# A change to a kernel

A Trainium2 kernel in raw Bass. Each change is traced through the code before it is run; then its result is given, and at the end why.

## The inputs

From the reference program:

~~~python
D_MODEL = 1024
BATCH = 1
SEQ = 256
DEPTH = 1
HG_HEADS = 4
HG_HEAD_K = 128
HG_HEAD_V = 128
HG_KEY = HG_HEADS * HG_HEAD_K
HG_VAL = HG_HEADS * HG_HEAD_V
GLA_HEADS = 4
GLA_HEAD_K = 64
GLA_HEAD_V = 128
GLA_KEY = GLA_HEADS * GLA_HEAD_K
GLA_VAL = GLA_HEADS * GLA_HEAD_V
GLA_GATE_RANK = 16
GLA_GATE_NORMALIZER = 16.0
MIX_WIDTH = HG_VAL + GLA_VAL
IN_SPLITS = (HG_KEY, HG_KEY, HG_VAL, HG_VAL, GLA_KEY, GLA_KEY, GLA_VAL, GLA_GATE_RANK, GLA_VAL)
IN_WIDTH = sum(IN_SPLITS)
CHUNK = 64
PEER_HEADS = 8
PEER_N_KEYS = 128
PEER_N_EXPERTS = PEER_N_KEYS * PEER_N_KEYS
PEER_QUERY_DIM = 256
PEER_HALF = PEER_QUERY_DIM // 2
PEER_TOPK = 16
PEER_BLOCK = 128
EPS = 1e-6
N_BRANCH = 4
BRANCH_W = D_MODEL // 2
DN_HEADS = 4
DN_DK = BRANCH_W // DN_HEADS
DN_DV = BRANCH_W // DN_HEADS
DN_CHUNK = 64
CONV_W = 4
GM_GROUPS = 4
GM_CH = BRANCH_W // GM_GROUPS
GM_CHUNK = 128
SW_HEADS = 8
SW_KV_HEADS = 2
SW_HD = BRANCH_W // SW_HEADS
SW_WINDOW = 128
SW_BLOCK = 128
MEM_LEN = 256
def setup_inputs(seed=0):
    out = dict(first_inputs(seed))
    for name, value in second_inputs(seed + 1).items():
        if name != "x":
            out[name + "_2"] = value
    return out
def setup_inputs(seed=0):
    import zlib
    import numpy as np
    out = dict(_drawn_inputs(seed))
    spreads = {}
    factors = {'hg_lower_logits': 4.292,
     'hg_norm_g': 3.03,
     'gla_norm_g': 2.877,
     'norm_mem_2': 6.334,
     'sinks_2': 120.897,
     'dn_norm_2': 4.532,
     'gm_norm_2': 8.0,
     'spatial_b_2': 5.462,
     'norm2_g': 2.878}
    for name, (base, spread) in spreads.items():
        noise = np.random.default_rng([zlib.crc32(name.encode()), seed]).standard_normal(out[name].shape)
        drawn = base * np.exp(spread * noise) if base else spread * noise
        out[name] = __import__('jax').numpy.asarray(drawn.astype(out[name].dtype))
    for name, factor in factors.items():
        out[name] = (out[name] * factor).astype(out[name].dtype)
    return out
~~~

## The kernel

This version passes the check below. Parts that the changes do not touch are left out, as marked.

~~~python
import concourse.bass as bass
from concourse import mybir
from contextlib import ExitStack
F32 = mybir.dt.float32
F32R = mybir.dt.float32r
U32 = mybir.dt.uint32
I32 = mybir.dt.int32
U8 = mybir.dt.uint8
ALU = mybir.AluOpType
ACT = mybir.ActivationFunctionType
AX = mybir.AxisListType
P = 128
D = 1024
T = 256
NT = T // P
KC = D // P
HALF = KC // 2
EPS = 1e-6
TILE = 512
RING = 3
# ... lines 21 to 27 left out
PH = 8
HP = 2 * PH
NKEY = 128
# ... lines 31 to 86 left out
def build(nc, t, out):
    ctx = ExitStack()
    with ctx:
        def sb(name, shape, dt=F32):
            return ctx.enter_context(nc.sbuf_tensor(name, shape, dt))
        def sem(name):
            return ctx.enter_context(nc.semaphore(name))
# ... lines 94 to 97 left out
        ident = sb("ident", [P, P])
# ... lines 99 to 103 left out
        cols = sb("cols", [P, 94])
# ... lines 105 to 109 left out
        big, ring, actT, past_actT = lease(("big", [P, NKEY * T], F32), ("ring", [P, RING, KC * TILE], F32), ("actT", [P, KC, T], F32), ("past_actT", [P, KC * T], F32))
# ... lines 111 to 115 left out
        ps = ctx.enter_context(nc.psum_tensor("ps", [P, 8, TILE], F32))
        C_N1, C_N2, C_PRE, C_MEM, C_LOG, C_BG, C_CONV, C_SB = 0, 8, 16, 24, 32, 40, 42, 90
# ... lines 118 to 152 left out
        esum = take_small(NT, PH)
        einv = take_small(NT, PH)
# ... lines 155 to 169 left out
        memT = take1(KC, T)
# ... lines 171 to 173 left out
        mixT = take1(KC, T)
        sqtmp = take1(NT, D)
# ... lines 176 to 182 left out
        mk_rest = [mixT[:, c] for c in range(KC)]
        mkv_new = sqtmp
        x0_then_norm_f_loaded = sem("x0_then_norm_f_loaded")
        params_loaded = sem("params_loaded")
        cols_then_mem_loaded = sem("cols_then_mem_loaded")
# ... lines 188 to 198 left out
        scaled_done = sem("scaled_done")
        transposed = sem("transposed")
        actT_done = [sem("actT_by_act"), sem("actT_by_dve")]
        group_done = sem("group_done")
        group_out = sem("group_out")
# ... lines 204 to 210 left out
        masks_then_pool_rows_done = sem("masks_then_pool_rows_done")
        lvl_exponent = sem("lvl_exponent")
        lvl_decay = sem("lvl_decay")
        lvl_scaled = sem("lvl_scaled")
# ... lines 215 to 222 stand in the diff
        wout_done = sem("wout_done")
        h_done = sem("h_done")
        sub_done = sem("sub_done")
        sub_out = sem("sub_out")
        gain_loaded_then_used = sem("gain_loaded_then_used")
# ... lines 228 to 241 left out
        piece_no = {name: k for k, name in enumerate(pieces)}
        loaded_pieces = [name for name in pieces if name[:2] != "up"]
        load_no = {name: k for k, name in enumerate(loaded_pieces)}
# ... lines 245 to 263 left out
        def wq_view(i):
            return ring_half[i % WQ_HOMES].rearrange("p (c n) -> p c n", c=KC)
        def mv_view(c):
            return ring_half[c // HALF].rearrange("p (c n) -> p c n", c=HALF)[:, c % HALF]
        groups1 = ["hq0", "hq1", "hf0", "hf1", "gqk0", "gqk1", "glow", "hi0", "hi1", "gv0", "gv1",
                   "hgate0", "hgate1", "ggate0", "ggate1",
                   "mk0", "wq00", "wq01", "wq10", "wq11", "wq20", "wq21", "wq30", "wq31", "mk1", "mv0", "mv1"]
        group_no = {g: i for i, g in enumerate(groups1)}
        mem_bank = {"mk0": 3, "mk1": 3, "mv0": 3, "mv1": 3}
        def gbank(g):
            if g in mem_bank:
                return mem_bank[g]
            return int(g[3]) if g[:2] == "wq" else group_no[g] % 4
        def query_used(i):
            return group_done, group_no["wq00"] + i + 1
        takeP = arena(big[:], NKEY * T)
        scaled_p = takeP(NT, D)
        qT = takeP(2 * QT_HOMES, T)
        takeP(HP * T - 2 * QT_HOMES * T)
        def query_T(i):
            return qT[:, 2 * (i % QT_HOMES):2 * (i % QT_HOMES) + 2]
        ssb = takeP(NT, HP, NKEY)
# ... lines 286 to 291 left out
        best = takeP(NT, PH, TOP)
# ... lines 293 to 307 left out
        gain_row = cross.rearrange("p h i -> p (h i)")
# ... lines 309 to 336 left out
        wq_loaded = [*query_then_mv_loaded, *tile_loaded]
        def wq_loads(i):
            return 16 * (i // WQ_HOMES + 1 + (loads_p[i - 3] if i in (3, 4) else 0))
# ... lines 340 to 355 left out
        keysT = mixed.rearrange("p n (a m) -> p (n a) m", m=NKEY)
        hn_ps = [ps[:, 6:8, :].rearrange("p b n -> p (b n)"), ps[:, 0:2, :].rearrange("p b n -> p (b n)")]
# ... lines 358 to 544 left out
        def _(sp):
# ... lines 546 to 559 left out
            for k in range(1, NP1):
                load_piece(k)
                if loaded_pieces[k] == "wo01":
                    sp.wait_ge(cum_done, 2 * NF)
                    sp.dma_start(gF, w_mem[:, 0:NF, 0:T]).then_inc(cols_then_mem_loaded, 16)
                    sp.dma_start(index_work.rearrange("p (c a) b -> p c (a b)", c=2), w_mem[:, NF:KC, 0:T]).then_inc(cols_then_mem_loaded, 16)
                if loaded_pieces[k] == "hgate0":
                    sp.dma_start(memtok, t["mem_2"].rearrange("b (n p) d -> p (b n) d", p=P)).then_inc(cols_then_mem_loaded, 16)
            sp.wait_ge(transposed, 8)
            sp.wait_ge(cols_then_mem_loaded, 64)
            sp.dma_start(gain_row, t["norm2_row"].partition_broadcast(P)).then_inc(gain_loaded_then_used, 16)
            sp.dma_start(keysT.rearrange("p a n -> p (a n)"), t["sub_keys_t"]).then_inc(cols_then_mem_loaded, 16)
            sp.wait_ge(piece_lo, NP1)
            for i in range(PH):
                if i == 2:
                    sp.wait_ge(wout_done, 4)
                elif i >= WQ_HOMES:
                    sp.wait_ge(*query_used(i - WQ_HOMES))
                src = t["peer_w_q"][:, i * T:(i + 1) * T].rearrange("(c p) n -> p c n", p=P)
                sp.dma_start(wq_view(i), src).then_inc(wq_loaded[i % WQ_HOMES], 16)
            sp.wait_ge(v_done, batch_of(rows_in["mixT"][0]) + 1)
            sp.wait_ge(cols_then_mem_loaded, 80)
            sp.dma_start(mixT, w_mem[:, :, T:2 * T]).then_inc(cols_then_mem_loaded, 16)
            for k in range(2):
                sp.wait_ge(*query_used(WQ_HOMES + k))
                sp.dma_start(ring_half[k].rearrange("p (c n) -> p c n", c=HALF), w_mem[:, HALF * k:HALF * (k + 1), TILE:2 * TILE]).then_inc(query_then_mv_loaded[k], 16)
            sp.wait_ge(group_out, group_no["mv1"] + 1)
            sp.dma_start(t["mkv_keep"], mkv_new.rearrange("p a n -> p (a n)")).then_inc(hq0a_then_mkv_moved, 16)
            sp.wait_ge(gain_loaded_then_used, 17)
# ... lines 589 to 618 left out
        def _(pool):
# ... lines 620 to 627 left out
            pool.memset(ident[:], 0.0).then_inc(pool_step, 1)
# ... lines 629 to 632 left out
            pool.affine_select(out=ident[:], in_=ident[:], compare_op=ALU.not_equal, fill=1.0, base=0,
# ... lines 634 to 659 left out
            for n in range(NT):
                pool.wait_ge(osum_done, n + 1)
                rsqrt(rstd_o[:, n], mean_o[:, n], sumsq_o[:, n], P, mhalf[:, 0:HEADS1]).then_inc(orstd_done, 1)
            for n in range(NT):
                pool.wait_ge(sumsq_done, 5 + n)
# ... lines 665 to 671 stand in the diff
                pool.wait_ge(hg_then_mean_done, 2 * n + 2)
                pool.tensor_tensor(rstd_x[:, one], mean_x[:, one], mhalf[:, 0:1], ALU.pow).then_inc(rstd_done, 1)
            for k in range(ROWS):
                n, s = k // SLOTS, k % SLOTS
                if k == PICKS * (UNITS - 2):
# ... lines 677 to 681 left out
                if earlier:
                    pool.wait_ge(v_done, batch_of(earlier[-1]) + 1)
                    if name == "mixT" and len(earlier) == 1:
                        pool.wait_ge(group_done, group_no["mk1"] + 1)
# ... lines 686 to 706 left out
        def _(act):
# ... lines 708 to 712 left out
            act.dma_start(cols[:], t["cols"]).then_inc(cols_then_mem_loaded, 16)
# ... lines 714 to 716 left out
            for n, loaded in enumerate((x0_then_norm_f_loaded, x1_then_out_stored)):
                act.wait_ge(loaded, 16)
                act.activation(sqtmp[:, n], resid[:, n], ACT.Square, accum_out=sumsq[:, n:n + 1]).then_inc(sumsq_done, 1)
            def copy_out_T(n_before, dst, gcol=None, first=4):
                for c in (2, 3, 6, 7):
                    act.wait_ge(transposed, n_before + c // 2 + 1)
                    src = ps[:, 4 + c // 2, (c % 2) * T:(c % 2 + 1) * T]
                    if gcol is None:
                        ins = act.activation(dst[:, c], src, ACT.Copy)
                    else:
                        ins = act.activation(dst[:, c], src, ACT.Copy, scale=cols[:, gcol + c:gcol + c + 1])
                    ins.then_inc(actT_done[0], 1)
            def copy_hi_T(n_before, gcol, chunks=range(KC)):
                for c in chunks:
                    act.wait_ge(transposed, n_before + c // 2 + 1)
                    src = ps[:, 4 + c // 2, (c % 2) * T:(c % 2 + 1) * T]
                    act.activation(xh[:, c], src, ACT.Copy, scale=cols[:, gcol + c:gcol + c + 1]).then_inc(actT_done[0], 1)
            def copy_hi_tiles(n_before, *names):
                for n in range(NT):
                    for half in range(2):
                        act.wait_ge(transposed, n_before + 2 * n + half + 1)
                        act.activation(xh[:, 4 * half:4 * half + 4, n * P:(n + 1) * P], ps[:, 4 + 2 * n + half, :].rearrange("p (c t) -> p c t", c=4), ACT.Copy).then_inc(actT_done[0], 1)
# ... lines 739 to 741 left out
            def piece_split_hi(name):
# ... lines 743 to 751 left out
                act.activation(part_of(hi2, name), raw_piece(name), ACT.Copy).then_inc(piece_hi, 1)
# ... lines 753 to 755 left out
            act.activation(hi2[:, 0, 0:D], raw2[:, 0, 0:D], ACT.Copy).then_inc(hq0a_then_dnq0a_hi, 1)
            act.wait_ge(cols_then_mem_loaded, 16)
            copy_hi_T(0, C_N1, range(HALF))
            act.wait_ge(tile_loaded[0], 16)
            act.activation(hi2[:, 0, D:2 * D], raw2[:, 0, D:2 * D], ACT.Copy).then_inc(piece_hi, 1)
            copy_hi_T(0, C_N1, range(HALF, KC))
# ... lines 762 to 764 left out
            def from_group(g):
                act.wait_ge(group_done, group_no[g] + 1)
                return ps[:, gbank(g), :]
            def out_group(g, dst, func, **kw):
                act.activation(dst, from_group(g), func, **kw).then_inc(group_out, 1)
# ... lines 770 to 777 left out
            out_group("gqk0", feat(qF[:, 4:6]), ACT.Copy, scale=GLA_SCALE)
            split_2nd_after("gqk0")
            out_group("gqk1", feat(kF[:, 4:6]), ACT.Copy)
            split_2nd_after("gqk1")
            act.wait_ge(group_done, group_no["glow"] + 1)
            act.activation(glowT[0:RANK], ps[0:RANK, gbank("glow"), 0:T], ACT.Copy).then_inc(group_out, 1)
# ... lines 784 to 787 left out
            for a in range(2):
                act.activation(zg[:, a], ps[:, 7, a * T:(a + 1) * T], ACT.Identity,
                               bias=cols[:, C_BG + a:C_BG + a + 1]).then_inc(act_step, 1)
# ... lines 791 to 793 left out
            link(act.activation(feat(zabs), feat(zabs), ACT.Exp, scale=-1.0))
            act.activation(feat(zabs), feat(zabs), ACT.Ln, bias=1.0).then_inc(softplus_done, 1)
            split_2nd_after("hi0")
            for a in range(NT):
                out_group(f"hi{a}", vtok[:, a, 0:TILE], ACT.Copy)
# ... lines 799 to 804 left out
            for a in range(NT):
                out_group(f"gv{a}", vtok[:, a, TILE:D], ACT.Copy)
            split_2nd_after("gv1")
            for l in range(1, LEVELS):
                level_decay(l)
                if l == 3:
                    act.wait_ge(cols_then_mem_loaded, 32)
                    for n in range(NT):
                        act.activation(sqtmp[:, n], memtok[:, n], ACT.Square, accum_out=sumsq_m[:, n:n + 1]).then_inc(sumsq_done, 1)
                if l == 4:
                    act.wait_ge(rstd_done, 3)
                    act.wait_ge(sumsq_done, 4)
                    for n in range(NT):
                        act.activation(memtok[:, n], memtok[:, n], ACT.Copy, scale=rstd_m[:, n:n + 1]).then_inc(mem_scaled, 1)
# ... lines 819 to 824 left out
            act.activation(dec[:, 1, :, 0:P], dec[:, 1, :, 0:P], ACT.Exp)
            act.activation(dec[:, 1, :, P:T], cum[:, :, P:T], ACT.Exp).then_inc(lvl_decay, 1)
            for c in range(KC):
                act.wait_ge(mem_T, c // 2 + 1)
                act.activation(memT[:, c], ps[:, c // 2, (c % 2) * T:(c % 2 + 1) * T], ACT.Copy, scale=cols[:, C_MEM + c:C_MEM + c + 1]).then_inc(memT_done, 1)
# ... lines 830 to 846 stand in the diff
            def out_memory(g):
                k = ("mk0", "mk1", "mv0", "mv1").index(g)
                out_group(g, mkv_new.rearrange("p a n -> p (a n)")[:, k * TILE:(k + 1) * TILE], ACT.Copy)
            def exponentials(u):
                n, r = unit_of(u)
# ... lines 852 to 855 left out
            def weigh(b):
                rows = rows_of(b)
                n, slots = rows[0] // SLOTS, range(rows[0] % SLOTS, rows[-1] % SLOTS + 1)
                now = slice(slots[0], slots[-1] + 1)
# ... lines 860 to 862 left out
                for s in slots:
                    ins = act.activation(wcol[:, n, s:s + 1], gel[:, n, s:s + 1], ACT.Copy, scale=gsoft[:, n, s:s + 1])
# ... lines 865 to 867 left out
                for s in slots:
                    ins = act.activation(diag[:, s % DIAGS], ident[:], ACT.Copy, scale=wcol[:, n, s:s + 1])
                ins.then_inc(diag_done, 1)
            def squares(n):
                banks = [ps[:, b:b + 2, :].rearrange("p b n -> p (b n)") for b in (2 - 2 * n, 4)]
                unread = (banks[0], probT[:, 512:512 + D] if n else banks[1])
                act.wait_ge(peer_out, 2 * n + 2)
                act.activation(unread[0], resid[:, n], ACT.Square, scale=D ** -0.5, accum_out=meansq_f[:, n:n + 1]).then_inc(sumsq_done, 1)
# ... lines 876 to 883 stand in the diff
                    out_scores(i - 1)
                    if i < PH - 1:
                        weigh(2 * i - 6)
                        weigh(2 * i - 5)
                elif i < 2:
                    out_scores(i)
            out_scores(PH - 1)
            for b in range(2 * PH - 8, BATCHES):
# ... lines 892 to 905 left out
            act.activation(hi2[:, 0, 0:D], raw2[:, 0, 0:D], ACT.Copy).then_inc(hq0a_then_dnq0a_hi, 1)
            act.activation(hi2[:, 0, D:2 * D], raw2[:, 0, D:2 * D], ACT.Copy).then_inc(piece_hi, 1)
# ... lines 908 to 910 left out
            act.activation(ba_hi, ba_w, ACT.Copy).then_inc(ba_split, 1)
# ... lines 912 to 920 left out
            for k, name in enumerate(("dnq", "dnk", "dnv")):
                for a in range(2):
                    f = 4 * k + 2 * a
                    act.activation(convin[:, f:f + 2, CONV - 1:], from2(f"{name}{a}").rearrange("p (f t) -> p f t", f=2), ACT.Copy).then_inc(g2_out, 1)
                    split_2nd_after(f"{name}{a}")
            act.wait_ge(ba_split, 3)
            act.activation(baT, ps[0:2 * DH, 7, 0:T], ACT.Copy).then_inc(ba_split, 1)
# ... lines 928 to 933 left out
            act.activation(flat(sqk), flat(convT[:, 0:2 * DH]), ACT.Square).then_inc(dnsilu_done, 1)
# ... lines 935 to 940 left out
            act.activation(flat(ba), ps[:, g2_bank["ba"], 0:2 * TH], ACT.Copy).then_inc(g2_out, 1)
# ... lines 942 to 945 left out
            link(act.activation(flat(dsp), flat(dsp), ACT.Exp, scale=-1.0))
# ... lines 947 to 960 left out
            for n in range(NT):
                act.activation(prob[:, n * TILE:(n + 1) * TILE], gv2[:, n], ACT.Square, accum_out=sumsq_v[:, n:n + 1]).then_inc(gmv_sq, 1)
            act.wait_ge(row_mm, 2)
            act.activation(flat(brow), ps[:, 6:8, :].rearrange("p b n -> p (b n)"), ACT.Copy).then_inc(brow_done, 1)
# ... lines 965 to 975 left out
            act.activation(flat(qrow), ps[:, 4:6, :].rearrange("p b n -> p (b n)"), ACT.Copy).then_inc(qrow_done, 1)
# ... lines 977 to 979 left out
            act.activation(flat(X), ps[:, 4:6, :].rearrange("p b n -> p (b n)"), ACT.Copy).then_inc(inverse_out, 1)
            for l in range(1, LEVELS):
                for n in range(NT):
                    act.wait_ge(y_mm, NT * (l - 1) + n + 1)
                    width = P // 4 if l < LEVELS - 1 else P // 2
                    act.activation(Y[:, 4 * n:4 * n + 4, 0:width], ps[:, 4 + n, :].rearrange("p (h c) -> p h c", h=DH)[:, :, 0:width], ACT.Copy).then_inc(y_out, 1)
# ... lines 986 to 992 left out
                if l < LEVELS - 1:
                    act.wait_ge(inverse_transposed, l + 1)
                    act.activation(flat(Z), ps[:, 6:8, :].rearrange("p b n -> p (b n)"), ACT.Copy).then_inc(inverse_out, 1)
# ... lines 996 to 998 left out
            act.activation(flat(du), ps[:, 4:6, :].rearrange("p b n -> p (b n)"), ACT.Copy).then_inc(du_done, 1)
            act.activation(flat(wT), ps[:, 6, :], ACT.Copy).then_inc(du_done, 1)
# ... lines 1001 to 1008 left out
            act.activation(flat(S1), ps[:, 7, :], ACT.Copy).then_inc(s1_done, 1)
            out_gates(0, 0)
            split_2nd_after("gate001")
            for n in range(NT):
                act.wait_ge(do_mm, n + 1)
                act.activation(prob[:, n * TILE:(n + 1) * TILE], ps[:, 4 + n, :], ACT.Square).then_inc(dosq_done, 1)
# ... lines 1015 to 1028 left out
            def sw_copy_T(n):
                act.wait_ge(s_tr, n + 1)
                act.activation(sw_rows[n][1], ps[:, (2 if n else 4):6, :].rearrange("p b n -> p (b n)"), ACT.Copy).then_inc(s_trout, 1)
# ... lines 1032 to 1048 left out
            for n in range(NT):
                prT = probT[:, n * 1024:(n + 1) * 1024]
                act.wait_ge(xs_tr, n + 1)
                act.activation(prT, ps[:, 4 + 2 * n:6 + 2 * n, :].rearrange("p b n -> p (b n)"), ACT.Copy).then_inc(xs_trout, 1)
            def y_hi(n):
                act.wait_ge(yT_mm, n + 1)
                b = 4 + 2 * (n % 2)
                act.activation(yh[:, 4 * n:4 * n + 4].rearrange("p c t -> p (c t)"), ps[:, b:b + 2, :].rearrange("p b n -> p (b n)"), ACT.Copy).then_inc(yT_hi, 1)
# ... lines 1057 to 1075 left out
            for h in range(2):
                for n in range(NT):
                    act.wait_ge(fin_mm, 2 * h + n + 1)
                    act.activation(gsb[:, n, h], ps[:, 2 * h + n, :], ACT.Square, scale=D ** -0.5, accum_out=meansq_p[:, h, n:n + 1]).then_inc(sumsq_done, 1)
        @block.vector
        def _(dve):
# ... lines 1082 to 1086 left out
            def mark(ins):
                steps[0] += 1
                ins.then_inc(dve_step, 1)
            def wait_marked():
                dve.wait_ge(dve_step, steps[0])
            for n in range(NT):
                dve.wait_ge(rstd_done, 1 + n)
                dve.tensor_scalar(scaled[:, n], resid[:, n], rstd[:, n:n + 1], None, ALU.mult).then_inc(scaled_done, 1)
            def copy_out_T(n_before, dst, gcol=None, first=4):
                for c in (0, 1, 4, 5):
                    dve.wait_ge(transposed, n_before + c // 2 + 1)
                    src = ps[:, 4 + c // 2, (c % 2) * T:(c % 2 + 1) * T]
                    if gcol is None:
                        ins = dve.tensor_copy(dst[:, c], src)
                    else:
                        ins = dve.tensor_scalar(dst[:, c], src, cols[:, gcol + c:gcol + c + 1], None, ALU.mult)
                    ins.then_inc(actT_done[1], 1)
            def copy_lo_T(rounded_before, gcol, chunks=range(KC)):
                for c in chunks:
                    dve.wait_ge(actT_done[0], rounded_before + 2 * (c // 2) + 2)
                    src = ps[:, 4 + c // 2, (c % 2) * T:(c % 2 + 1) * T]
                    dve.scalar_tensor_tensor(xl[:, c], src, cols[:, gcol + c:gcol + c + 1], xh[:, c].bitcast(F32), ALU.mult, ALU.subtract).then_inc(actT_done[1], 1)
            def copy_lo_tiles(rounded_before, *names):
                for n in range(NT):
                    for half in range(2):
                        dve.wait_ge(actT_done[0], rounded_before + 2 * n + half + 1)
                        cut = (slice(None), slice(4 * half, 4 * half + 4), slice(n * P, (n + 1) * P))
                        dve.tensor_tensor(xl[cut], ps[:, 4 + 2 * n + half, :].rearrange("p (c t) -> p c t", c=4), xh[cut].bitcast(F32), ALU.subtract).then_inc(actT_done[1], 1)
# ... lines 1115 to 1138 left out
            dve.tensor_copy(masks[:, LEVELS], ident[:]).then_inc(masks_then_pool_rows_done, 1)
# ... lines 1140 to 1150 left out
            dve.wait_ge(group_out, group_no["hf1"] + 1)
# ... lines 1152 to 1161 left out
            for f in range(NF):
                for n in range(NT):
                    tok = slice(n * P, n * P + P)
                    dve.tensor_tensor_scan(cum[:, f, tok], ones, gF[:, f, tok], 0.0, ALU.mult, ALU.add).then_inc(cum_done, 1)
# ... lines 1166 to 1204 left out
                    piece_split_lo(next_piece(LEVEL_PIECES1[l - 1], 2))
            dve.wait_ge(params_loaded, 48)
            dve.wait_ge(group_out, group_no["ggate1"] + 1)
            for n in range(NT):
                for a in range(2):
# ... lines 1210 to 1216 stand in the diff
            wait_marked()
            for n in range(NT):
                dve.wait_ge(orstd_done, n + 1)
                for h in range(HEADS1):
                    dve.scalar_tensor_tensor(mixed[:, n, h * P:(h + 1) * P], ps[:, 4 + 2 * n + h // 4, (h % 4) * P:(h % 4 + 1) * P],
# ... lines 1222 to 1225 left out
                half, n = k // 2, k % 2
                dve.wait_ge(wout_done, k + 1)
                part = resid[:, n, half * TILE:(half + 1) * TILE]
                dve.tensor_tensor(part, part, ps[:, 4 * half + n, :], ALU.add).then_inc(h_done, 1)
# ... lines 1230 to 1247 stand in the diff
                for score, rest, top, index in halves:
                    mark(dve.max_index(index[:, 0:8], top[:, 0:8], score))
                    mark(dve.match_replace(rest, top[:, 0:8], score, NEG))
                wait_marked()
# ... lines 1252 to 1256 left out
                for at, a0, a1, nb in ((0, 0, FULL, TOP), (FULL * TOP, FULL, TOP, 4)):
                    mark(dve.tensor_tensor(cand[:, 0:count, at:at + (a1 - a0) * nb].rearrange("p c (a b) -> p c a b", b=nb),
                                           bcast(stop_[:, 0, 0:count, a0:a1], 3, nb), bcast(stop_[:, 1, 0:count, 0:nb], 2, a1 - a0), ALU.add))
                wait_marked()
                top16 = best[:, n, h0:h0 + count]
# ... lines 1262 to 1264 left out
                dve.tensor_scalar(ntop[:, n, h0:h0 + count], top16[:, :, 0], -1.0, None, ALU.mult)
# ... lines 1266 to 1278 left out
                mark(dve.tensor_copy(sidxf[:, :, 0:count], sidx[:, :, 0:count]))
                wait_marked()
                places = pos[:, 0:count].rearrange("p h k -> p (h k)")
                for k, shift in enumerate((0, 2, 4)):
# ... lines 1283 to 1293 left out
                for a in range(2):
                    by_head = pick[:, a, 0:m].rearrange("p (h k) j -> p h k j", k=TOP)
                    mark(dve.tensor_tensor(by_head, by_head, bcast(sidxf[:, a, 0:count], 2, TOP), ALU.mult))
# ... lines 1297 to 1301 left out
                dve.tensor_copy(idx[:, n, TOP * h0:TOP * h0 + m], idxf[:, 0:m]).then_inc(idx_done, 1)
            def search_head(j):
                search(j // PH, j % PH, 1, (j + 1) // 2 if j % 2 else 0)
            def softmax(u):
                n, r = unit_of(u)
                heads = slice(2 * r, 2 * r + 2)
# ... lines 1308 to 1320 left out
            def mean_square(n):
                one = slice(n, n + 1)
# ... lines 1323 to 1326 left out
            def scale_rows(n):
                dve.wait_ge(rstd_done, 6 + n)
                dve.tensor_scalar(scaled2[:, n], scaled2[:, n], rstd_x[:, n:n + 1], None, ALU.mult).then_inc(scaled_done, 1)
            def dot_rows(first, last):
                for k in range(first, last):
                    n, s = k // SLOTS, k % SLOTS
                    row = row_home[home_of[k]][:, 0:D]
                    dve.wait_ge(row_loaded[home_of[k]], row_count(k))
                    ins = dve.tensor_tensor_reduce(out=row, in0=row, in1=hn_ps[n], scale=1.0, scalar=0.0, op0=ALU.mult, op1=ALU.add,
                                                   accum_out=dots[:, n, s:s + 1])
# ... lines 1337 to 1342 stand in the diff
                if j == PH:
                    dve.wait_ge(group_out, group_no["wq31"] + 1)
                    dve.tensor_tensor(hn_ps[1], scaled_p[:, 1], gain_row, ALU.mult).then_inc(gain_loaded_then_used, 1)
                    dve.wait_ge(gain_loaded_then_used, 17)
                if j == NT * PH - 1:
# ... lines 1348 to 1352 left out
                if j + 2 < NT * PH:
                    search_head(j + 2)
                if j == PH + 1:
                    add_peer(0)
                    normed(0)
                if j == PH + 3:
# ... lines 1359 to 1379 left out
            for k, name in enumerate(("dnq", "dnk", "dnv")):
                dve.wait_ge(g2_out, g2_no[name + "1"] + 1)
                for tap in reversed(range(CONV)):
                    for f in range(4 * k, 4 * k + 4):
                        w = cols[:, C_CONV + tap * 12 + f:C_CONV + tap * 12 + f + 1]
                        src = convin[:, f, tap:tap + T]
                        if tap == CONV - 1:
                            mark(dve.tensor_scalar(convT[:, f], src, w, None, ALU.mult))
                        elif tap:
                            mark(dve.scalar_tensor_tensor(convT[:, f], src, w, convT[:, f], ALU.mult, ALU.add))
                        else:
                            ins = dve.scalar_tensor_tensor(convT[:, f], src, w, convT[:, f], ALU.mult, ALU.add)
# ... lines 1392 to 1413 left out
            for a, v in enumerate((dg, brk, rqs)):
# ... lines 1415 to 1453 left out
            dve.tensor_tensor(Z, bcast(ident[:], 1, TH), BT, ALU.subtract).then_inc(z0_done, 1)
# ... lines 1455 to 1581 left out
            for n in range(NBR):
                if n:
                    piece_split_lo(f"up{n}0", f"up{n}1")
                for k, (tau, half) in enumerate(up_order):
# ... lines 1586 to 1616 left out
        def _(pe):
            def keep_busy(bank, count):
                for _ in range(count):
                    pe.matmul(ps[:, bank, 0:P], ident[:], ident[:], start=True, stop=True)
            def transpose_by_tile(src, tile_ready, idle=(0, 0, 0)):
                for n in range(NT):
                    keep_busy(3, idle[n])
                    tile_ready(n)
                    for c in range(KC):
                        ins = pe.transpose(ps[:, 4 + c // 2, (c % 2) * T + n * P:(c % 2) * T + (n + 1) * P], src[:, n, c * P:(c + 1) * P], ident[:])
# ... lines 1627 to 1629 left out
            def transpose_to_tiles(src, tile_ready, idle=(0, 0)):
                for n in range(NT):
                    keep_busy(0, idle[n])
                    tile_ready(n)
                    for c in range(KC):
                        ins = pe.transpose(ps[:, 4 + 2 * n + c // 4, (c % 4) * P:(c % 4 + 1) * P], src[:, n, c * P:(c + 1) * P], ident[:])
                        if c % 4 == 3:
                            ins.then_inc(transposed, 1)
            def bank_free(g):
# ... lines 1639 to 1653 stand in the diff
                if before:
                    pe.wait_ge(g2_out, before[-1] + 1)
                return ps[:, g2_bank[g], :]
            def bank_for(g):
                if g in g2_no:
                    return bank_for2(g)
                bank_free(g)
                return ps[:, gbank(g), :]
            def signal_of(name):
                return group_done if piece_no[name] < NP1 else g2_done
            def need_split(name, chunks=KC):
# ... lines 1665 to 1667 left out
            def three_products(o, cases, fresh=None, chunks=KC):
                for c in range(chunks):
                    if fresh is not None:
                        pe.wait_ge(actT_done[1], fresh + c + 1)
                    for k, (a, b) in enumerate(cases(c)):
                        ins = pe.matmul(o, a, b, start=(c == 0 and k == 0), stop=(c == chunks - 1 and k == 2))
                return ins
            def feature_tile(o, w, f, fresh=None):
                w_hi, w_lo = w
                cut = slice(f * P, (f + 1) * P)
                return three_products(o, lambda c: ((w_hi[:, c, cut], xh[:, c]), (w_hi[:, c, cut], xl[:, c]), (w_lo[:, c, cut], xh[:, c])), fresh)
            def token_tile(o, w, n, cut=slice(0, T)):
                w_hi, w_lo = w
                tok = slice(n * P, (n + 1) * P)
                return three_products(o, lambda c: ((xh[:, c, tok], w_hi[:, c, cut]), (xh[:, c, tok], w_lo[:, c, cut]), (xl[:, c, tok], w_hi[:, c, cut])))
# ... lines 1683 to 1692 left out
            def half_sum(o, name, n):
                w_hi, w_lo = need_split(name, HALF)
                s, tok = int(name[-1]), slice(n * P, (n + 1) * P)
                for c in range(HALF):
                    x_hi, x_lo = xh[:, HALF * s + c, tok], xl[:, HALF * s + c, tok]
                    for k, (a, b) in enumerate(((x_hi, w_hi), (x_hi, w_lo), (x_lo, w_hi))):
# ... lines 1699 to 1714 left out
            transpose_by_tile(scaled, lambda n: pe.wait_ge(scaled_done, n + 1), (20, 0, 15))
# ... lines 1716 to 1718 left out
            ins.then_inc(group_done, 1)
            pe.wait_ge(group_out, group_no["glow"] + 1)
# ... lines 1721 to 1726 left out
            def diagonal_scores(q, k):
                for tau in range(NT):
                    tok = slice(tau * P, tau * P + P)
                    for h in range(HEADS1):
                        f, rows = head_rows(h)
                        ins = pe.matmul(ps[:, 4 + 2 * tau + PLACE[h] // 4, (PLACE[h] % 4) * P:(PLACE[h] % 4 + 1) * P], k[rows, f, tok], q[rows, f, tok], start=True, stop=True)
                    ins.then_inc(lvl_scores, 1)
            def level_scores(n, q, k):
                m = 1 << (n - 1)
                for tau in range(NT):
                    pe.wait_ge(lvl_kept, 2 * tau + 2 if n == 1 else kept_until(n - 1, tau))
                    tok = slice(tau * P, tau * P + P)
                    for h in range(HEADS1):
                        f, rows = head_rows(h)
                        at = (PLACE[h] % 4) * P
                        ins = pe.matmul(ps[:, 4 + 2 * tau + PLACE[h] // 4, at:at + P // 2], k[rows, f, tok], later_half(q[rows, f, tok], m), start=True, stop=True)
                    ins.then_inc(lvl_scores, 1)
            def transpose_memory(chunks):
                for c in chunks:
                    for n in range(NT):
                        ins = pe.transpose(ps[:, c // 2, (c % 2) * T + n * P:(c % 2) * T + (n + 1) * P], memtok[:, n, c * P:(c + 1) * P], ident[:])
# ... lines 1748 to 1753 left out
            for l in range(LEVELS):
                if l < 4:
# ... lines 1756 to 1758 left out
                    token_piece(name, banks, group_done)
                if l == LEVELS - 1:
                    pe.wait_ge(group_out, group_no["ggate1"] + 1)
# ... lines 1762 to 1766 left out
            transpose_memory(range(HALF, KC))
# ... lines 1768 to 1772 left out
            for n in range(NT):
                if n:
                    pe.wait_ge(cross_out, 1)
                for h in range(HEADS1):
                    o = ps[:, 4 + 2 * n + h // 4, (h % 4) * P:(h % 4 + 1) * P]
# ... lines 1778 to 1784 stand in the diff
                        pe.wait_ge(memT_done, KC)
                    if k < 32 and k % 16 == 0:
                        pe.wait_ge(cols_then_mem_loaded, 64 + 2 * k)
                    g, step = (f"mk{k // 16}", k % 16) if k < 32 else (f"mv{(k - 32) // KC}", k % KC)
                    c = step % KC
                    if step == 0:
                        bank_free(g)
                        if g == "mv0":
                            for half in range(2):
                                pe.wait_ge(query_then_mv_loaded[half], 16 * (len(range(half, PH, WQ_HOMES)) + 1))
                    if k < 32:
                        a, w = step // KC, (mk_half, mk_rest)[k // 16]
                        ins = pe.matmul(ps[:, gbank(g), a * T:(a + 1) * T], w[c][:, a * P:(a + 1) * P], memT[:, c], start=(c == 0), stop=(c == KC - 1))
                    else:
                        n = (k - 32) // KC
                        ins = pe.matmul(ps[:, gbank(g), :], memT[:, c, n * P:(n + 1) * P], mv_view(c), start=(c == 0), stop=(c == KC - 1))
                    if k in (15, 31, 39, 47):
                        ins.then_inc(group_done, 1)
            memory(0, 9)
            def mixed_ready(n):
                if n:
                    memory(9, 11)
                pe.wait_ge(mixed_done, (n + 1) * HEADS1)
            transpose_to_tiles(mixed, mixed_ready)
            pe.wait_ge(memT_done, KC)
            for half in range(2):
                for piece in range(2):
                    token_piece(f"wo{half}{piece}", [ps[:, 4 * half + n, :] for n in range(NT)], wout_done,
                                lambda n: pe.wait_ge(actT_done[1], 8 + 2 * n + 2))
# ... lines 1814 to 1836 stand in the diff
                for k in rows_of(b):
                    n, s = k // SLOTS, k % SLOTS
                    for half in range(2):
# ... lines 1840 to 1851 stand in the diff
                    weighted_rows(2 * i - 8)
                    weighted_rows(2 * i - 7)
            key_scores(PH - 1)
            for b in range(2 * PH - 10, BATCHES):
                weighted_rows(b)
                if 8 <= b < 24:
                    memory(2 * b, 2 * b + 2)
            keep_busy(3, 20)
            pe.wait_ge(peer_out, 4)
            transpose_by_tile(scaled2, lambda n: pe.wait_ge(scaled_done, 4 + n + 1), (0, 0, 3))
# ... lines 1862 to 1868 left out
            for n in range(NT):
                ins = pe.transpose(o[:, n * 2 * DH:(n + 1) * 2 * DH], baT[:, n * P:(n + 1) * P], ident[0:2 * DH, 0:2 * DH])
# ... lines 1871 to 1884 left out
            def repeat_row(b, a, m):
                for th in range(TH):
                    if m is ident:
                        ins = pe.transpose(th_out(b, th), rep[:, a, th], ident[:])
# ... lines 1889 to 1895 left out
            repeat_row(6, 1, ident)
# ... lines 1897 to 1905 left out
            repeat_row(4, 2, ident)
            feature_pieces("swq")
            def tokens_by_row(a):
                for th in range(TH):
                    n, h = th // DH, th % DH
                    ins = pe.transpose(th_out(6, th), convT[:, (1 + a) * DH + h, n * P:(n + 1) * P], ident[:])
# ... lines 1912 to 1917 left out
            for n in range(NT):
                ins = token_tile(o[:, T + n * P:T + (n + 1) * P], w, n, slice(P, 2 * P))
# ... lines 1920 to 1922 left out
            for th in range(TH):
                ins = pe.transpose(th_out(4, th), Z[:, th], ident[:])
# ... lines 1925 to 2093 left out
            for n in range(NBR):
# ... lines 2095 to 2097 left out
                for k, (tau, half) in enumerate(up_order):
# ... lines 2099 to 2105 left out
                    tok = slice(tau * P, (tau + 1) * P)
                    three_products(ps[:, 4 + k, :], lambda c: ((yh[:, 4 * n + c, tok], w_hi[:, c]), (yh[:, 4 * n + c, tok], w_lo[:, c]),
                                                               (yl[:, 4 * n + c, tok], w_hi[:, c])), chunks=4).then_inc(up_mm, 1)
            pe.wait_ge(g2_out, len(groups2))
            transpose_to_tiles(merged, lambda n: pe.wait_ge(merged_done, n + 3), (0, 5))
            for half in range(2):
                for s in range(2):
                    for n in range(NT):
                        if half == 0 and s == 0:
                            pe.wait_ge(actT_done[1], 24 + 2 * n + 2)
# ... lines 2116 to 2183 left out
~~~

## The check

Each version is built for the chip and then run in the instruction-level simulator with its race detector on. The run must end, and the outputs must be finite and agree with the reference within bounds. A version can fail by a data race, a semaphore race, a deadlock, NaN or inf, wrong values, a read of memory that it has not written, or a refusal by the build. The simulator fills memory that was never written with NaN and refuses most reads of bytes that still belong to an earlier tile.

## Change 1, to the kernel above

~~~diff
--- before.py
+++ after.py
@@ -215,8 +215,8 @@
         lvl_scores = sem("lvl_scores")
         lvl_kept = sem("lvl_kept")
         cross_out = sem("cross_out")
-        o_done = sem("o_done")
-        osq_done = sem("osq_done")
+        o_then_query_done = sem("o_then_query_done")
+        osq_then_query_out = sem("osq_then_query_out")
         osum_done = sem("osum_done")
         orstd_done = sem("orstd_done")
         mixed_done = sem("mixed_done")
@@ -665,7 +665,7 @@
                 rsqrt(rstd_h[:, n:n + 1], mean_h[:, n:n + 1], sumsq_h[:, n:n + 1], D, mhalf[:, 0:1]).then_inc(rstd_done, 1)
             mv_used = (group_done, group_no["mv1"] + 1)
             home_ready = {"ring3": query_used(3), "ring4": query_used(4), "ring5": (wout_done, 4), "ring2": query_used(PH - 1),
-                          "actT": query_used(PH - 1), "query0": (sub_done, PH), "query1": (group_done, group_no["mk0"] + 1), "keys": (sub_done, PH),
+                          "actT": query_used(PH - 1), "query0": (sub_done, PH + 1), "query1": (group_done, group_no["mk0"] + 1), "keys": (sub_done, PH + 1),
                           "mixT": (mem_T, 4), "memT": mv_used, "ring0": mv_used, "ring1": mv_used, "mkv": (hq0a_then_mkv_moved, 32)}
             def inverse_rms(n):
                 one = slice(n, n + 1)
@@ -830,17 +830,30 @@
             act.wait_ge(lvl_scores, 2 * (LEVELS + 1) + 1)
             act.activation(cross.rearrange("p h i -> p (h i)"), ps[:, 6:8, :].rearrange("p b n -> p (b n)"), ACT.Copy).then_inc(cross_out, 1)
             for n in range(NT):
-                act.wait_ge(o_done, n + 1)
-                act.activation(sqtmp[:, n], ps[:, 4 + 2 * n:6 + 2 * n, :].rearrange("p b n -> p (b n)"), ACT.Square).then_inc(osq_done, 1)
+                act.wait_ge(o_then_query_done, n + 1)
+                act.activation(sqtmp[:, n], ps[:, 4 + 2 * n:6 + 2 * n, :].rearrange("p b n -> p (b n)"), ACT.Square).then_inc(osq_then_query_out, 1)
             copy_hi_tiles(4)
             for name in ("wo00", "wo01"):
                 split_2nd_after(name)
             for n in range(NT):
                 act.wait_ge(h_done, 3 + n)
                 act.activation(vtok[:, n], resid[:, n], ACT.Square, accum_out=sumsq_h[:, n:n + 1]).then_inc(sumsq_done, 1)
-            copy_out_T(8, actT, C_N2)
+            def copy_hn(n):
+                for j, c in enumerate((2, 3, 6, 7)):
+                    act.wait_ge(transposed, 8 + 2 * n + c // 4 + 1)
+                    ins = act.activation(actT[:, c, n * P:(n + 1) * P], ps[:, 4 + 2 * n + c // 4, (c % 4) * P:(c % 4 + 1) * P], ACT.Copy,
+                                         scale=cols[:, C_N2 + c:C_N2 + c + 1])
+                    if j % 2:
+                        ins.then_inc(actT_done[0], 1)
+            copy_hn(0)
+            def out_tile_scores(n):
+                act.wait_ge(sub_done, n + 1)
+                act.activation(ssb[:, n, 0:2].rearrange("p a j -> p (a j)"), ps[:, 2, 2 * n * P:2 * (n + 1) * P], ACT.Copy).then_inc(sub_out, 1)
+            def out_tile_query(n):
+                src = ps[:, 0, :].rearrange("p (a t) -> p a t", a=2)
+                return act.activation(query_T(0)[:, :, n * P:(n + 1) * P], src[:, :, n * P:(n + 1) * P], ACT.Copy)
             def out_scores(i):
-                act.wait_ge(sub_done, i + 1)
+                act.wait_ge(sub_done, i + 2)
                 act.activation(ssb[:, :, 2 * i:2 * i + 2].rearrange("p n a j -> p n (a j)"), ps[:, 2, :].rearrange("p (n m) -> p n m", n=NT), ACT.Copy).then_inc(sub_out, 1)
             def out_query(i):
                 out_group(f"wq{i // 2}{i % 2}", feat(query_T(i)), ACT.Copy)
@@ -876,8 +889,16 @@
                 act.wait_ge(hg_then_mean_done, 2 * n + 1)
                 act.activation(unread[1], scaled2[:, n], ACT.Square, scale=D ** -0.5, accum_out=meansq_x[:, n:n + 1]).then_inc(sumsq_done, 1)
             out_memory("mk0")
-            for i in range(PH):
+            act.wait_ge(o_then_query_done, NT + 1)
+            out_tile_query(0).then_inc(osq_then_query_out, 1)
+            copy_hn(1)
+            out_tile_scores(0)
+            act.wait_ge(group_done, group_no["wq00"] + 1)
+            out_tile_query(1).then_inc(group_out, 1)
+            for i in range(1, PH):
                 out_query(i)
+                if i == 1:
+                    out_tile_scores(1)
                 if i == 2:
                     exponentials(0)
                 if i >= 3:
@@ -1210,7 +1231,7 @@
                     g = gate1[:, n, a * TILE:(a + 1) * TILE].rearrange("p (h v) -> p h v", h=4)
                     mark(dve.tensor_tensor(g, g, bcast(gnorm[:, a], 1, 4), ALU.mult))
             for n in range(NT):
-                dve.wait_ge(osq_done, n + 1)
+                dve.wait_ge(osq_then_query_out, n + 1)
                 dve.tensor_reduce(sumsq_o[:, n], sqtmp[:, n].rearrange("p (h v) -> p h v", h=HEADS1), AX.X, ALU.add).then_inc(osum_done, 1)
                 if n == 0:
                     piece_split_lo("wo01")
@@ -1230,18 +1251,18 @@
             for n in range(NT):
                 dve.wait_ge(rstd_done, 4 + n)
                 dve.tensor_scalar(scaled_p[:, n], resid[:, n], rstd_h[:, n:n + 1], None, ALU.mult).then_inc(scaled_done, 1)
-            copy_out_T(8, actT, C_N2)
+                for j, c in enumerate((0, 1, 4, 5)):
+                    dve.wait_ge(transposed, 8 + 2 * n + c // 4 + 1)
+                    ins = dve.tensor_scalar(actT[:, c, n * P:(n + 1) * P], ps[:, 4 + 2 * n + c // 4, (c % 4) * P:(c % 4 + 1) * P],
+                                            cols[:, C_N2 + c:C_N2 + c + 1], None, ALU.mult)
+                    if j % 2:
+                        ins.then_inc(actT_done[1], 1)
             iota16 = iota[:, 0:TOP]
-            dve.wait_ge(gain_loaded_then_used, 16)
-            for k in range(2):
-                dve.wait_ge(actT_done[k], 16)
-            dve.wait_ge(scaled_done, 4)
-            mark(dve.tensor_tensor(hn_ps[0], scaled_p[:, 0], gain_row, ALU.mult))
             def search(n, h0, count, signalled):
                 m = count * TOP
                 heads = range(count)
                 halves = [(ssb[:, n, 2 * (h0 + h) + a], srest[:, 2 * h + a], stop_[:, a, h], sidx[:, a, h]) for h in heads for a in range(2)]
-                dve.wait_ge(sub_out, h0 + count)
+                dve.wait_ge(sub_out, h0 + count + (1 if n or h0 else 0))
                 for score, rest, top, index in halves:
                     mark(dve.max(top[:, 0:8], score))
                 wait_marked()
@@ -1337,6 +1358,11 @@
                     if k + 1 in BATCH_ENDS:
                         ins.then_inc(dot_done, 1)
             search_head(0)
+            dve.wait_ge(gain_loaded_then_used, 16)
+            for k in range(2):
+                dve.wait_ge(actT_done[k], 16)
+            dve.wait_ge(scaled_done, 4)
+            mark(dve.tensor_tensor(hn_ps[0], scaled_p[:, 0], gain_row, ALU.mult))
             search_head(1)
             for j in range(NT * PH):
                 first = TOP * j
@@ -1639,15 +1665,16 @@
                 same = [k for k in range(group_no[g]) if gbank(groups1[k]) == gbank(g)]
                 if same:
                     pe.wait_ge(group_out, same[-1] + 1)
+            def query_products(i, tok):
+                o, w = ps[:, i % 2, :].rearrange("p (a t) -> p a t", a=2), wq_view(i)
+                for a in range(2):
+                    for c in range(KC):
+                        ins = pe.matmul(o[:, a, tok], w[:, c, a * P:(a + 1) * P], actT[:, c, tok], start=(c == 0), stop=(c == KC - 1))
+                return ins
             def query_features(i):
                 pe.wait_ge(wq_loaded[i % WQ_HOMES], wq_loads(i))
-                w = wq_view(i)
-                g = f"wq{i // 2}{i % 2}"
-                bank_free(g)
-                for a in range(2):
-                    for c in range(KC):
-                        ins = pe.matmul(ps[:, gbank(g), a * T:(a + 1) * T], w[:, c, a * P:(a + 1) * P], actT[:, c, :], start=(c == 0), stop=(c == KC - 1))
-                ins.then_inc(group_done, 1)
+                bank_free(f"wq{i // 2}{i % 2}")
+                query_products(i, slice(0, T)).then_inc(group_done, 1)
             FRESH = {"hq0": 0, "dnq0": 16}
             def bank_for2(g):
                 before = [k for k in range(g2_no[g]) if g2_bank[groups2[k]] == g2_bank[g]]
@@ -1778,7 +1805,7 @@
                     ins = pe.matmul(o, own[:, n, PLACE[h]], vtok[:, n, h * P:(h + 1) * P], start=True, stop=(n == 0))
                     if n:
                         ins = pe.matmul(o, cross[:, PLACE[h]], vtok[:, 0, h * P:(h + 1) * P], start=False, stop=True)
-                ins.then_inc(o_done, 1)
+                ins.then_inc(o_then_query_done, 1)
             def memory(first, last):
                 for k in range(first, last):
                     if k == 0:
@@ -1814,23 +1841,35 @@
             pe.wait_ge(actT_done[1], 16 - 4)
             memory(11, 14)
             pe.wait_ge(h_done, 4)
-            for n in range(NT):
+            def transpose_hn(n):
                 pe.wait_ge(scaled_done, 2 + n + 1)
                 for c in range(KC):
-                    ins = pe.transpose(ps[:, 4 + c // 2, (c % 2) * T + n * P:(c % 2) * T + (n + 1) * P], scaled_p[:, n, c * P:(c + 1) * P], ident[:])
-                    if n == NT - 1 and c % 2:
+                    ins = pe.transpose(ps[:, 4 + 2 * n + c // 4, (c % 4) * P:(c % 4 + 1) * P], scaled_p[:, n, c * P:(c + 1) * P], ident[:])
+                    if c % 4 == 3:
                         ins.then_inc(transposed, 1)
-                if n == 0:
-                    memory(14, 16)
+            def tile_scores(i, n):
+                for a in range(2):
+                    ins = pe.matmul(ps[:, 2, (2 * n + a) * P:(2 * n + a + 1) * P], query_T(i)[:, a, n * P:(n + 1) * P], keysT[:, 2 * i + a], start=True, stop=True)
+                return ins
+            transpose_hn(0)
+            memory(14, 16)
+            for k in range(2):
+                pe.wait_ge(actT_done[k], 14)
+            pe.wait_ge(wq_loaded[0], wq_loads(0))
+            bank_free("wq00")
+            query_products(0, slice(0, P)).then_inc(o_then_query_done, 1)
+            transpose_hn(1)
+            pe.wait_ge(cols_then_mem_loaded, 80)
+            pe.wait_ge(osq_then_query_out, NT + 1)
+            tile_scores(0, 0).then_inc(sub_done, 1)
             for k in range(2):
                 pe.wait_ge(actT_done[k], 16)
+            query_products(0, slice(P, T)).then_inc(group_done, 1)
             def key_scores(i):
                 pe.wait_ge(group_out, group_no[f"wq{i // 2}{i % 2}"] + 1)
-                if i:
-                    pe.wait_ge(sub_out, i)
+                pe.wait_ge(sub_out, i + 1)
                 for n in range(NT):
-                    for a in range(2):
-                        ins = pe.matmul(ps[:, 2, (2 * n + a) * P:(2 * n + a + 1) * P], query_T(i)[:, a, n * P:(n + 1) * P], keysT[:, 2 * i + a], start=True, stop=True)
+                    ins = tile_scores(i, n)
                 ins.then_inc(sub_done, 1)
             def weighted_rows(b):
                 pe.wait_ge(diag_done, b + 1)
@@ -1840,12 +1879,13 @@
                         ins = pe.matmul(ps[:, 4 + 2 * n + half, :], diag[:, s % DIAGS], row_home[home_of[k]][:, D + half * TILE:D + (half + 1) * TILE],
                                         start=(s == 0), stop=(s == SLOTS - 1))
                 ins.then_inc(v_done, 1)
-            for i in range(PH):
+            for i in range(1, PH):
                 query_features(i)
-                if i == 0:
-                    pe.wait_ge(cols_then_mem_loaded, 80)
-                if i < 2:
-                    key_scores(i)
+                if i == 1:
+                    pe.wait_ge(group_out, group_no["wq00"] + 1)
+                    pe.wait_ge(sub_out, 1)
+                    tile_scores(0, 1).then_inc(sub_done, 1)
+                    key_scores(1)
                 elif i > 2:
                     key_scores(i - 1)
                 if 4 <= i < PH - 1:
~~~

### Trace

1. Hunks in diff order.
   - `o_done` and `osq_done` become `o_then_query_done` and `osq_then_query_out`, each with later counts.
   - Pool `home_ready`: `sub_done` thresholds go from PH to PH + 1.
   - ACT: `copy_out_T(8, ...)` becomes `copy_hn(n)`, reading banks 4+2n and 5+2n. New helpers are `out_tile_scores` (bank 2) and `out_tile_query` (bank 0). The wq loop starts at 1.
   - DVE: the rename; per-tile copies into `actT`; the `hn_ps[0]` product moves after `search_head(0)`; the `sub_out` threshold changes.
   - PE: `query_products`, `transpose_hn`, `tile_scores`; head 0 is split by token tile; the `key_scores` waits change.

2. Counts of `transposed`. It was 8 before (the wait `sp.wait_ge(transposed, 8)` follows four from the first transposes and four from `mixed`). `transpose_hn(n)` increments at c=3 and c=7, so tile 0 gives 9 and 10, tile 1 gives 11 and 12. Readers wait 8+2n+c//4+1: tile 0 waits 9 and 10, tile 1 waits 11 and 12. The total of 12 equals the old total, so later offsets hold.

3. Counts of `actT_done`. Before: 8 from layer start plus 4 from the tiles, 12 on each. `if j % 2` gives two per tile: 14 after tile 0, 16 after tile 1. PE waits 14 before `query_products(0, slice(0, P))` and 16 before `slice(P, T)`. Closed, with ACT and DVE each strict FIFO.

4. `o_then_query_done`: two from the `o` loop, then 3 from the first query product. ACT waits NT + 1 = 3. `osq_then_query_out`: two squares, then 3 from `out_tile_query(0)`; PE waits 3. DVE waits 1 and 2 for the squares. The third increments follow both on the same producing engine, so no wait can be met by the wrong one.

5. Can head 0 deadlock? PE: transposes of tile 0 (scaled_done 3), memory 14 and 15 (group_done 16), product tile 0 (o 3), `transpose_hn(1)` (scaled_done 4), wait osq 3, scores (sub_done 1), wait 16s, product tile 1 (group_done 17). ACT: `copy_hn(0)`, `out_memory("mk0")`, wait 3, query tile 0, `copy_hn(1)`, scores 0, wait 17, query tile 1 (group_out 17). DVE: scale 0, copy 0, scale 1, copy 1, `search_head(0)` on sub_out 1. Every wait is fed by an instruction that does not depend on it. No cycle.

6. Bank 0: does PE write it during ACT's read of tile 0? The write `query_products(0, slice(P, T))` stands after `pe.wait_ge(osq_then_query_out, NT + 1)`, so the read is over. A start flag there clears bits of the bank but not data, by the Trainium skill's PSUM page, and the tile 0 sums are already complete and copied. Each a-group finishes before the next starts. Closed.

7. Bank 2. First write is `tile_scores(0, 0)`, after the earlier ggate1 and `memT_done` waits. ACT copies columns 0:256, sub_out 1. PE at i=1 waits group_out 17 and sub_out 1, writes 256:512, sub_done 2. `key_scores(1)` waits group_out 18 and sub_out 2. ACT then runs `out_query(1)`, `out_tile_scores(1)` (sub_out 2), `out_scores(1)` on sub_done 3. Middle trip i=4: `key_scores(3)` waits sub_out 4, which `out_scores(2)` gives. Last: `key_scores(7)` makes sub_done 9 = PH + 1, matching the Pool thresholds.

8. `search`: n=0, h0=0 waits 1, when `ssb[:, 0, 0:2]` is written. h0=1 waits 3. h0=7 waits 9. n=1, h0=0 waits 2, the tile 1 write. All correct. `out_tile_scores(1)` writes `ssb[:, 1]`, disjoint from the search of tile 0.

9. Moved `hn_ps[0]` write to banks 6 and 7: it still waits for both `actT_done` at 16, so both copiers of tile 1 are through; `search_head(1)`'s `wait_marked` covers its mark. Closed.

10. Now the banks of the copies: can ACT and DVE be in one bank together? Before, chunk c stood in bank 4 + c//2. DVE's chunks 0,1,4,5 lay in banks 4 and 6, ACT's 2,3,6,7 in banks 5 and 7: never shared. Now the source is `ps[:, 4 + 2 * n + c // 4, (c % 4) * P:...]`. For n=0:
   - DVE c=0,1: bank 4, columns 0:256. ACT c=2,3: bank 4, columns 256:512.
   - DVE c=4,5: bank 5. ACT c=6,7: bank 5.
   For n=1 the same pairs share banks 6 and 7.

11. Does anything order them? For tile 0, ACT's c=2 waits only `transposed` 9, and so does DVE's c=0. Neither waits on the other's `actT_done`. ACT has issued its `sumsq_h` squares and DVE has written `scaled_p[:, 0]` before this, so both are typically parked on the same increment and start together. For c=4 and c=6 both wait 10. In tile 1 ACT first runs `out_memory` and `out_tile_query(0)`, but no wait separates its reads from DVE's there either.

12. Are two reads harmless? The Trainium skill's PSUM page says no two engines may access one bank × quadrant at the same time; it counts ScalarE-read with VectorE-read at disjoint columns as a collision, returning wrong data. Both accesses cover all 128 partitions. The surrounding code respects this: `copy_lo_T` waits `rounded_before + 2 * (c // 2) + 2`, both ACT chunks of the bank rather than the one chunk it subtracts, and `copy_lo_tiles` waits for the whole bank's ACT copy. The new copies have no such wait.

13. PE's `transpose_hn(1)` writes banks 6 and 7, and tile 0 is read from 4 and 5: disjoint. The aliasing of `qT` with earlier buffers in `big` rests on omitted lines and is not judged.

14. Counts, waits and values hold up. The one fault found is an unordered ACT and DVE access to bank 4, then 5, 6 and 7, met first at tile 0, where both wake on `transposed` 9. The forecast is a PSUM bank conflict, reported as a data race; the remaining doubt is whether the check flags a pair of reads.

Verdict before the run: it fails with a data race (chance of passing: 20 in 100).

### Result

The version failed with a data race.

~~~text
PsumBankConflict: PSUM bank conflict (core 0): Activation READ(ps) and the earlier DVE READ(ps) both use PSUM bank 4, partitions 0-31, and nothing orders them: the earlier instruction is DVE instruction #138 and engine Activation is only synchronized with DVE instructions through #136.
Prior Instruction I-3585 : DVE TensorScalarPtr wait:S[transposed]>=9 out=[dt.float32@actT_set+256:[[2048, 128], [1, 128]]] in=[dt.float32@ps_set+2176:[[4096, 128], [1, 128]], dt.float32@cols_set+9:[[94, 128], [1, 1]]] op0=AluOpType.mult reverse0=False op1=AluOpType.bypass reverse1=False apply_transpose=False is_tensor_scalar_addr=False is_scalar_tensor_tensor=False is_tensor_tensor_scan=False negate_second_output=False  update:S[actT_by_dve]++1
Current Instruction I-1559 : ACT Activation wait:S[transposed]>=9 out=[dt.float32@actT_set+512:[[2048, 128], [1, 128]]] in=[dt.float32@ps_set+2304:[[4096, 128], [1, 128]], 0, dt.float32@cols_set+10:[[94, 128], [1, 1]], 0] func=ActivationFunctionType.Copy 
~~~

## Trying a fix

Steps 10 to 12 found this fault. The message shows tile 0 in bank 4: DVE reads c=1 at `ps_set+2176`, Activation reads c=2 at `ps_set+2304`, both waiting on `transposed` 9. A repair must separate the readers; assigning whole banks per engine needs no new wait.

~~~diff
--- before.py
+++ after.py
@@ -840,5 +840,5 @@
                 act.activation(vtok[:, n], resid[:, n], ACT.Square, accum_out=sumsq_h[:, n:n + 1]).then_inc(sumsq_done, 1)
             def copy_hn(n):
-                for j, c in enumerate((2, 3, 6, 7)):
+                for j, c in enumerate((4, 5, 6, 7)):
                     act.wait_ge(transposed, 8 + 2 * n + c // 4 + 1)
                     ins = act.activation(actT[:, c, n * P:(n + 1) * P], ps[:, 4 + 2 * n + c // 4, (c % 4) * P:(c % 4 + 1) * P], ACT.Copy,
@@ -1252,5 +1252,5 @@
                 dve.wait_ge(rstd_done, 4 + n)
                 dve.tensor_scalar(scaled_p[:, n], resid[:, n], rstd_h[:, n:n + 1], None, ALU.mult).then_inc(scaled_done, 1)
-                for j, c in enumerate((0, 1, 4, 5)):
+                for j, c in enumerate((0, 1, 2, 3)):
                     dve.wait_ge(transposed, 8 + 2 * n + c // 4 + 1)
                     ins = dve.tensor_scalar(actT[:, c, n * P:(n + 1) * P], ps[:, 4 + 2 * n + c // 4, (c % 4) * P:(c % 4 + 1) * P],
~~~

DVE now reads only banks 4 and 6, ACT only 5 and 7. All eight chunks are still written once, and each engine still adds two per tile, so the waits for 14 and 16 hold. DVE waits for `transposed` 9 and 11, ACT for 10 and 12. The remaining risk is a second fault behind the first, likely in storage on left-out lines, now that `search_head(0)` starts earlier. Chance of passing: 85 in 100.

The patched version passed the check.

The run confirms that the copies of `copy_hn` and of the DVE loop no longer meet in a bank; the patched version was not run on a chip. The patch cures the fault and adds no wait. It gives up one overlap: ACT's first copy of a tile now waits for `transposed` 10 or 12, so it cannot run beside the transposes of chunks 4 to 7. The two hunks were tested only together.

## Why change 1 failed

The rule that decides the case comes from the Trainium skill's PSUM page and from the simulator's message: two engines may not be in one bank and quadrant at once, and two reads at different columns count too. By that page a chip would be harmed when the reads overlap in time: it raises `PSUM_COLLISION`, and the colliding readers mostly get wrong data. Before the change, `ps[:, 4 + c // 2, ...]` gave each engine banks of its own, with no wait needed between them.

The trace in hindsight. Steps 10 to 12 decided it and hold. The result settles the doubt in step 14 whether a pair of reads is flagged.

Step 3's count of 12 holds on recount for Activation: `copy_hi_T` increments once per chunk over KC = 8, and `copy_hi_tiles` adds 4. The DVE calls stand on left-out lines, but `pe.wait_ge(actT_done[1], 16 - 4)` agrees with 12.

Step 7's order after `memT_done` and step 2's base of 8 lean partly on left-out lines; step 13 says so of the `big` aliasing. The pass of the patched version supports the semaphore counts in the simulator.

To carry over. When a change re-lays tiles across PSUM banks while ACT and DVE share the copying, list for each engine the bank of every chunk again. Any two accesses of different engines to one bank and quadrant need an order between them, and two reads at different columns are no exception.
